# A change to a kernel

A Trainium2 kernel in Tile. Each change is traced through the code before it is run; then its result is given, and at the end why.

## The inputs

From the reference program:

~~~python
D_MODEL = 1024
BATCH = 1
SEQ = 128
DEPTH = 2
DEC_BATCH = 1
DEC_SEQ = 1024
PAST_LEN = 128
GRID_W = 64
D_FF = 4 * D_MODEL
EPS = 1e-6
D_RNN = D_MODEL // 2
RNN_BLOCKS = 8
RNN_BLOCK = D_RNN // RNN_BLOCKS
CONV_W = 4
LRU_C = 8.0
D_POOL = D_MODEL // 2
POOL_WINDOWS = (2, 4, 8, 16)
POOL_GROUP = D_POOL // len(POOL_WINDOWS)
N_HEADS = 16
QK_NOPE = 64
QK_ROPE = 32
V_HEAD = 64
Q_RANK = 384
KV_RANK = 256
ROPE_BASE = 10000.0
Q_BLOCK = 128
kernel_name = "hybrid_rglru_pool_mla_dit_step"
~~~

The reference program's inputs, by name, type and shape:

~~~text
x_prompt: float32 [1, 128, 1024]
x_sample: float32 [1, 1024, 1024]
state_l0_lru: float32 [1, 2, 512]
cache_l1_ckv: float32 [1, 128, 256]
cache_l1_kpe: float32 [1, 128, 32]
c: float32 [1, 1024]
c_ctx: float32 [1024]
l0_w_mod: float32 [1024, 6144]
l0_b_mod: float32 [6144]
l0_g_mix: float32 [1024]
l0_g_ffn: float32 [1024]
l0_w_in: float32 [1024, 1536]
l0_conv_w: float32 [4, 512]
l0_conv_b: float32 [512]
l0_lru_w_a: float32 [2, 8, 64, 64]
l0_lru_b_a: float32 [2, 512]
l0_lru_w_i: float32 [2, 8, 64, 64]
l0_lru_b_i: float32 [2, 512]
l0_lru_lam: float32 [2, 512]
l0_pool_w: float32 [4, 128, 128]
l0_pool_scale: float32 [512]
l0_w_out: float32 [1024, 1024]
l0_ffn_w1: float32 [1024, 4096]
l0_ffn_w2: float32 [4096, 1024]
l1_w_mod: float32 [1024, 6144]
l1_b_mod: float32 [6144]
l1_g_mix: float32 [1024]
l1_g_ffn: float32 [1024]
l1_w_in: float32 [1024, 672]
l1_g_q: float32 [384]
l1_w_qb: float32 [384, 1536]
l1_g_kv: float32 [256]
l1_w_kvb: float32 [256, 2048]
l1_w_out: float32 [1024, 1024]
l1_ffn_w1: float32 [1024, 4096]
l1_ffn_w2: float32 [4096, 1024]
g_final: float32 [1024]
~~~

## The kernel

This version passes the check below. Parts that the changes do not touch are left out, as marked.

~~~python
import numpy as np
import concourse.bass as bass
import concourse.tile as tile
from concourse import mybir
from concourse.masks import make_identity
F32 = mybir.dt.float32
F32R = mybir.dt.float32r
AF = mybir.ActivationFunctionType
OP = mybir.AluOpType
AX = mybir.AxisListType
PSUM = bass.MemoryType.PSUM
DRAM = bass.MemoryType.DRAM
_E = mybir.EngineType
MANUAL = {_E.PE, _E.DVE}
P = 128
D = 1024
KT = D // P
NS = 1024
NP = 128
T = NS + NP
CH = 384
NC = T // CH
SPLIT = NS - 2 * CH
Q = 288
NQ = T // Q
QS = NS - (NQ - 1) * Q
GAP = 8
TL = T + GAP
POFF = NS + GAP
LCH = [(0, 384), (384, 384), (768, 392)]
PADW = TL + 16
NK = T + NP
DFF = 4096
EPS = 1e-6
HEADS = 16
QR = 384
KVR = 256
SCALE = 96.0 ** -0.5
WINDOWS = (2, 4, 8, 16)
V_BMOD = [0, 48]
V_GMIX = [96, 112]
V_GFFN = [104, 120]
V_GFIN = 128
V_CW = 136
V_CB = 152
V_BA = 156
V_BI = 164
V_LAM = 172
V_PS = 180
V_H0 = 184
V_GQ = 192
V_GKV = 195
V_N = 200
LATE = (("A11", 0), ("A12", 1), ("S3", 5), ("A22", 4), ("S2", 3), ("S1", 6), ("S4", 2))
PLAIN = (14, 15)
SLOW = {5} | {5 + 15 * r // 2 + d for r in range(16) for d in (5, 7)}
SB, TB, GB, OB = 3, 3, 1, 1
ORDER = {"pe": "Q0 Q1 Q2 T0 T1 T2 P F", "act": "Y X H0 H1 E0 E1 E2 H2", "ve": "Y X M0 M1 M2 B L0 L1 L2"}
def body(tc, A, O):
    with tc.manual_schedule(engines={mybir.EngineType.PE}):
        emit(tc, A, O)
def emit(tc, A, O):
    nc = tc.nc
    act = nc.scalar.activation
    ve = nc.vector
    po = nc.gpsimd
    mm = nc.tensor.matmul
    def pool(name, bufs=1, side="left", space=None):
        kw = dict(name=name, bufs=bufs, reuse_waits="tile")
        if space is not None:
            kw["space"] = space
        if space != DRAM:
            kw["side"] = side
        else:
            kw.pop("reuse_waits")
        return tc.tile_pool(**kw)
    class Scope:
        def __init__(self, *a, **k):
            self.cm = pool(*a, **k)
            self.p = self.cm.__enter__()
            self.n = a[0]
            self.i = 0
        def t(self, shape, dt=F32, tag=None, bufs=None):
            self.i += 1
            nm = f"{self.n}_{tag or 't'}_{self.i}"
            kw = dict(name=nm)
            kw["tag"] = tag or nm
            if bufs is not None:
                kw["bufs"] = bufs
            return self.p.tile(list(shape), dt, **kw)
        def close(self):
            self.cm.__exit__(None, None, None)
    class Each:
        def __init__(self, name, side="left"):
            self.name, self.side, self.all = name, side, []
        def t(self, shape, dt=F32, tag=None, bufs=None):
            self.all.append(Scope(f"{self.name}{len(self.all)}", side=self.side))
            return self.all[-1].t(shape, dt, tag, bufs)
        def close(self):
            while self.all:
                self.all.pop().close()
# ... lines 102 to 107 left out
    def bank():
        return state["ps"].t([P, 512], tag="b", bufs=8)
    cond = cs.t([P, KT, 2])
    nc.sync.dma_start(cond, A["cond"])
# ... lines 112 to 126 left out
    sc_ffn = [cs.t([P, KT, 2]) for _ in range(2)]
    def split(hi, lo, src, eng=ve):
        if eng is None:
            po.tensor_scalar(hi, src, 1.0, 0.0, op0=OP.mult, op1=OP.add)
            eng = po
        else:
            act(hi, src, AF.Copy)
        eng.tensor_tensor(lo, src, hi.bitcast(F32), op=OP.subtract)
    def mm3(out, wh, wl, hh, hl, start, stop):
        mm(out, wh, hh, start=start, stop=False)
        mm(out, wh, hl, start=False, stop=False)
        mm(out, wl, hh, start=False, stop=stop)
    def load(src, cols=1024, scope=None, bufs=8):
        raw = (scope or wp).t([P, 1024], tag="at" if scope and bufs == 3 else "raw", bufs=bufs if scope else 3)
        nc.sync.dma_start(raw[:, :cols], src)
        return raw[:, :cols]
    def parts(raw, scope=None, tag="hl", bufs=3, eng=ve):
        s = scope or state["wl"]
        cols = raw.shape[-1]
        h = s.t([P, cols], F32R, tag=tag + "h", bufs=bufs)
        l = s.t([P, cols], F32R, tag=tag + "l", bufs=bufs)
        split(h, l, raw, eng=eng)
        return h, l
    def unit(src, cols=1024, scope=None, tag="hl", bufs=3, eng=ve):
        return parts(load(src, cols), scope, tag, bufs, eng)
    def mod_scale(l, which):
        o, g0, f0 = ((sc_mix, V_GMIX, 8), (sc_ffn, V_GFFN, 32))[which]
        g = vec[:, g0[l]:g0[l] + KT].unsqueeze(2).to_broadcast([P, KT, 2])
        ve.scalar_tensor_tensor(o[l], mod[l][:, f0:f0 + KT, :], 1.0, g, op0=OP.add, op1=OP.mult)
    def mod_steps(l, r, scope=None, bufs=8):
        pm = bank()
        ve.memset(pm, 0.0)
        for k in range(KT):
            raw = load(A[f"w_mod{l}"][k * P:(k + 1) * P, r * 1024:(r + 1) * 1024], scope=scope, bufs=bufs)
            for hf in range(2):
                g = 32 * (2 * (k % 2) + hf)
                mm(pm[g:g + 2, :], sil[:, k, :], raw[:, hf * 512:(hf + 1) * 512],
                   start=k < 2, stop=k >= KT - 2, tile_position=(0, g))
            yield
        row = (scope or wp).t([P, 512], tag="at" if scope and bufs == 3 else "raw", bufs=bufs if scope else 3)
        act(row, pm, AF.Copy)
        tp = bank()
# ... lines 169 to 178 left out
    def mod_slow(l, r, s, rs):
        acc = [s.t([P, CH], tag="acc", bufs=2) for _ in range(2)]
        for k in range(KT):
            if k % 3 == 0:
                raws = rs.t([P, 2, 2, Q], F32R, tag="at", bufs=3).rearrange("p a b q -> p (a b q)").bitcast(F32)
            raw = raws[:, k % 3 * CH:(k % 3 + 1) * CH]
            nc.sync.dma_start(raw, A[f"w_mod{l}"][k * P:(k + 1) * P, r * CH:(r + 1) * CH])
            for q in range(2):
                if k == 0:
                    ve.tensor_scalar(acc[q], raw, sil[:, k, q:q + 1], None, op0=OP.mult)
                else:
                    ve.scalar_tensor_tensor(acc[q], raw, sil[:, k, q:q + 1], acc[q], op0=OP.mult, op1=OP.add)
        pm = bank()
        ve.memset(pm, 0.0)
# ... lines 193 to 205 left out
    def run(*gens):
        for g in gens:
            for _ in g:
                pass
    def groups(c, ch=Q):
        cut = NS - c * ch
        return [(0, ch, 0)] if cut >= ch else [(0, cut, 0), (cut, ch, 1)]
    class Norm:
        def __init__(self, n, scope, ch=Q):
            self.n, self.s, self.ch = n, scope, ch
            self.acc, self.rs = {}, {}
        def square(self, c, x, eng=po, acc=None):
            if c not in self.acc:
                self.acc[c] = self.s.t([P, self.ch], tag="acc", bufs=2) if acc is None else acc
                act(self.acc[c], x, AF.Square)
            else:
                q = self.s.t([P, self.ch], tag="sq", bufs=2)
                act(q, x, AF.Square)
                eng.tensor_tensor(self.acc[c], self.acc[c], q, op=OP.add)
# ... lines 225 to 261 left out
    def tick(us):
        for g in list(ahead):
            g[1] -= us
            if g[1] <= 0:
                g[1] = next(g[0], None)
                if g[1] is None:
                    ahead.remove(g)
    def begin(g):
        ahead.append([g, next(g)])
    class Tail:
        def __init__(self, norm, x, apply=None, eng=lambda c, m: po, wait=(2.5,) * NQ):
            self.norm, self.x, self.apply, self.due, self.eng, self.wait = norm, x, apply, [], eng, wait
        def after(self, c, m):
            self.norm.square(c, self.x[c][:, m, :], self.eng(c, m))
            if m == KT - 1:
                begin(self.norm.stat(c, self.ready, wait=self.wait[c]))
        def ready(self, c):
            if self.apply:
                self.apply(c)
            else:
                self.due.append(c)
    def accum(x, b, m, c, gate, gap=0):
        for a, e, g in groups(c):
            o = gap if g else 0
            xv = x[c][:, m, a:e]
            done = ve.scalar_tensor_tensor(xv, b[:, a + o:e + o], gate[:, m, g:g + 1], xv, op0=OP.mult, op1=OP.add)
        return done.ins if hasattr(done, "ins") else done
    def project(u, hs, c):
        b = bank()
        wh, wl = u
        hh, hl = hs[c]
        n = hh.shape[-1]
        for k in range(KT):
            mm3(b[:, :n], wh[:, k * P:(k + 1) * P], wl[:, k * P:(k + 1) * P], hh[:, k, :], hl[:, k, :],
                k == 0, k == KT - 1)
        tick(n / 99)
        return b
    def chunk_pairs(s, n, ch=Q):
        return [(s.t([P, KT, ch], F32R), s.t([P, KT, ch], F32R)) for _ in range(n)]
    ht = Scope("ht")
    hs = chunk_pairs(ht, NC, CH)
# ... lines 303 to 307 left out
    def first_norm(c):
        for k in range(KT):
            nm.square(c, xin[c][:, k, :], eng=ve)
        yield from nm.stat(c)
        for k in range(KT):
            xv = xin[c][:, k, :]
            for a, b, g in groups(c, CH):
                ve.scalar_tensor_tensor(xv[:, a:b], xv[:, a:b], sc_mix[0][:, k, g:g + 1], nm.rs[c][:, a:b],
                                        op0=OP.mult, op1=OP.mult)
    def shifted(c):
        for k in range(KT):
            xv = xin[c][:, k, :]
            for a, b, g in groups(c, CH):
                sh = mod[0][:, k, g:g + 1]
                act(hs[c][0][:, k, a:b], xv[:, a:b], AF.Identity, bias=sh)
                ve.scalar_tensor_tensor(hs[c][1][:, k, a:b], xv[:, a:b], sh, hs[c][0][:, k, a:b].bitcast(F32),
                                        op0=OP.add, op1=OP.subtract)
    w0 = lambda m: unit(A["w_in0"][m])
    lam = vec[:, V_LAM:V_LAM + 8]
    kap = cs.t([P, 8])
# ... lines 328 to 332 left out
        ve.tensor_scalar(l2, l1, 1.0, None, op0=OP.add)
        ve.reciprocal(l3, l2)
        ve.tensor_scalar(l2, l1, -1.0, 1.0, op0=OP.mult, op1=OP.add)
        ve.tensor_tensor(l0, l2, l3, op=OP.mult)
        for _ in range(3):
            ve.tensor_tensor(l0, l0, l0, op=OP.mult)
        ve.tensor_scalar(l1, l0, 2.0, None, op0=OP.add)
        ve.reciprocal(l2, l1)
        ve.tensor_tensor(l1, l0, l2, op=OP.mult)
        ve.tensor_tensor(l2, l1, l1, op=OP.mult)
# ... lines 343 to 346 left out
        ve.tensor_tensor(l3, l3, l1, op=OP.mult)
        ve.tensor_scalar(l2, lam, -1.0, 0.0, op0=OP.mult, op1=OP.max)
        ve.scalar_tensor_tensor(kap, l3, 2.0, l2, op0=OP.mult, op1=OP.add)
        ve.tensor_scalar(kap, kap, 4.0, None, op0=OP.mult)
# ... lines 351 to 377 left out
    def evac(dst, off, b, c, f):
        act(dst[:, off + c * CH:off + c * CH + (CH if c < 2 else SPLIT)], b[:, :(CH if c < 2 else SPLIT)], f)
        if c == 2:
            act(dst[:, off + POFF:off + POFF + NP], b[:, SPLIT:CH], f)
    def pads(t, p0):
        po.memset(t[:, 0:p0], 0.0)
        po.memset(t[:, p0 + NS:p0 + POFF], 0.0)
        po.memset(t[:, p0 + TL:PADW], 0.0)
# ... lines 386 to 390 left out
    def first_units(*cm):
        for c, m in cm:
            evac(xr[m], 2, project(u3[m], hs, c), c, AF.Copy)
# ... lines 394 to 405 left out
    ns.close()
    u = w0(3)
    first_units((1, 1), (1, 2), (2, 0))
    sr = Scope("ring", side="right")
    sl = Scope("slots", side="right")
    ring = lambda: sr.t([P, TL], tag="r", bufs=8)
    cslot = lambda: sl.t([P, PADW], tag="c", bufs=3)
    pslot = lambda: sl.t([P, PADW], tag="p", bufs=3)
    def conv(m, xr):
        xc = cslot()[:, :TL]
        ve.tensor_scalar(xc, xr[:, 0:TL], vec[:, V_CW + m:V_CW + m + 1], vec[:, V_CB + m:V_CB + m + 1],
                         op0=OP.mult, op1=OP.add)
        for k in range(1, 4):
            ve.scalar_tensor_tensor(xc, xr[:, k:k + TL], vec[:, V_CW + 4 * k + m:V_CW + 4 * k + m + 1], xc,
                                    op0=OP.mult, op1=OP.add)
        return xc
    def gates(m, xc):
        xh = sl.t([P, TL], F32R, tag="xh", bufs=1)
        xl = sl.t([P, TL], F32R, tag="xl", bufs=1)
        split(xh, xl, xc)
        gh, gl = parts(load(A["w_gate"][m], 512), sl, "wg", 1)
        yield
        out = []
        for d in range(2):
            for g in range(2):
                wc = slice((2 * d + g) * P, (2 * d + g + 1) * P)
                bias = vec[:, (V_BA, V_BI)[g] + 4 * d + m:(V_BA, V_BI)[g] + 4 * d + m + 1]
                z = ring()
                for o, n in LCH:
                    b = bank()
                    mm3(b[:, :n], gh[:, wc], gl[:, wc], xh[:, o:o + n], xl[:, o:o + n], True, True)
                    act(z[:, o:o + n], b[:, :n], AF.Sigmoid, bias=bias)
                out.append(z)
        yield out
    def lru(m, xc, z):
        R, I = [z[0], z[2]], [z[1], z[3]]
        S = [ring() for _ in range(2)]
        Q = [ring() for _ in range(2)]
        for d in range(2):
            act(S[d], R[d], AF.Tanh, scale=kap[:, 4 * d + m:4 * d + m + 1])
        for d in range(2):
            act(R[d], R[d], AF.Exp, scale=kap2[:, 4 * d + m:4 * d + m + 1])
        for d in range(2):
            po.tensor_scalar(R[d], R[d], 1.0, 1.0, op0=OP.mult, op1=OP.add)
            ve.scalar_tensor_tensor(Q[d], S[d], 1.0, R[d], op0=OP.add, op1=OP.mult)
            ve.scalar_tensor_tensor(R[d], Q[d], -4.0, R[d], op0=OP.add, op1=OP.mult)
            po.tensor_scalar(Q[d], R[d], -0.5, -1.0, op0=OP.mult, op1=OP.add)
            po.tensor_tensor(I[d], I[d], xc, op=OP.mult)
        for d in range(2):
            act(S[d], S[d], AF.Sqrt)
        for d in range(2):
            ve.scalar_tensor_tensor(S[d], S[d], -0.5, R[d], op0=OP.mult, op1=OP.mult)
            ve.tensor_tensor(I[d], S[d], I[d], op=OP.mult)
            h = R[d]
            for a, e, init in ((0, NS, vec[:, V_H0 + 4 * d + m:V_H0 + 4 * d + m + 1]), (POFF, TL, 0.0)):
                r = slice(a, e) if d == 0 else slice(e - 1, a - 1 if a else None, -1)
                ve.tensor_tensor_scan(h[:, r], Q[d][:, r], I[d][:, r], init, op0=OP.mult, op1=OP.add)
        ve.tensor_copy(lst[:, m:m + 1], R[0][:, TL - 1:TL])
        ve.tensor_copy(lst[:, 4 + m:5 + m], R[1][:, POFF:POFF + 1])
        for a, e in ((0, NS), (POFF, TL)):
            ve.tensor_tensor(xr[m][:, a:e], R[0][:, a:e], R[1][:, a:e], op=OP.add)
    def rnn_out(m, y):
        act(y[:, :TL], y[:, :TL], AF.Gelu_apprx_tanh)
        for a, e in ((0, NS), (POFF, TL)):
            ve.tensor_tensor(xr[m][:, a:e], xr[m][:, a:e], y[:, a:e], op=OP.mult)
    def windows(g, pb):
        w = WINDOWS[g]
        tmp = [cslot(), cslot()]
        cur, k, n, i = pb, 1, PADW, 0
        while k < w:
            nx = tmp[i % 2]
            n -= k
            ve.tensor_tensor(nx[:, :n], cur[:, :n], cur[:, k:k + n], op=OP.add)
            cur, k, i = nx, 2 * k, i + 1
        s0 = 8 - w // 2
        for off, j in ((0, 0), (POFF, 0), (NS - 8, 8), (TL - 8, 8)):
            e = cur[:, s0 + off:s0 + off + 8]
            po.tensor_tensor(e, e, edge[:, g, j:j + 8], op=OP.mult)
        d = tmp[i % 2][:, :TL]
        ve.scalar_tensor_tensor(d, cur[:, s0:s0 + TL], 1.0 / w, pb[:, 8:8 + TL], op0=OP.mult, op1=OP.subtract)
        dh = sl.t([P, TL], F32R, tag="xh", bufs=1)
        dl = sl.t([P, TL], F32R, tag="xl", bufs=1)
        split(dh, dl, d)
        pw = parts(load(A["w_pool"][:, g * P:(g + 1) * P], P), sl, "pw", 1)
        yield
        for o, n in LCH:
            b = bank()
            mm3(b[:, :n], pw[0], pw[1],
                dh[:, o:o + n], dl[:, o:o + n], True, True)
            act(pb[:, o:o + n], b[:, :n], AF.Copy, scale=vec[:, V_PS + g:V_PS + g + 1])
        nc.sync.dma_start(pd[g][:, :NS], pb[:, :NS])
        nc.sync.dma_start(pd[g][:, NS:], pb[:, POFF:TL])
        yield
    mods = iter([s for r in (2, 3, 4, 5) for s in [(r, i) for i in range(KT + 1)]])
    mgen = {}
    def mod_bg(n):
        for _ in range(n):
            s = next(mods, None)
            if s is not None:
                if s[0] not in mgen:
                    mgen[s[0]] = mod_steps(0, s[0])
                next(mgen[s[0]])
    pd = dr.t([4, P, T])
    xcs, gl_, wnd = {}, {}, {}
    def before_gates(m):
        gl_[m] = gates(m, xcs[m])
        next(gl_[m])
    def recurrence(m):
        z = next(gl_[m])
        if m in (1, 2):
            next(wnd[4 - m])
        lru(m, xcs[m], z)
        if m < 3:
            xcs[m + 1] = conv(m + 1, xr[m + 1])
    HOOKS = {(3, 0): [(recurrence, 0), (before_gates, 1)], (10, 0): [(recurrence, 1)],
             (4, 0): [(next, 3), (before_gates, 2)], (9, 0): [(recurrence, 2)],
             (5, 0): [(next, 2), (before_gates, 3)], (8, 0): [(recurrence, 3), (next, 1)],
             (6, 0): [(next, 1), (next, 0)], (7, 0): [(next, 0)]}
    def hook(w, c):
        mod_bg(1 + (c == 2))
        for f, i in HOOKS.get((w, c), ()):
            f(wnd[i] if f is next else i)
    xcs[0] = conv(0, xr[0])
    before_gates(0)
    first_units((2, 1), (2, 2))
    order = (3, 11, 10, 4, 9, 5, 8, 6, 7)
    for i, w in enumerate(order):
        if i + 1 < len(order):
            un = w0(order[i + 1])
        else:
            us0 = [unit(A["l0_w_out"][k * P:(k + 1) * P, :]) for k in (7, 6)]
        if w == 3:
            dst, off = xr.setdefault(w, gslot()), 2
        elif w > 7:
            dst, off = pslot(), 8
            wnd[w - 8] = windows(w - 8, dst)
        else:
            dst, off = (cslot if w == 5 else pslot)(), 0
        if off:
            pads(dst, off)
        else:
            po.memset(dst[:, NS:POFF], 0.0)
        for c in range(NC):
            evac(dst, off, project(u, hs, c), c, AF.Copy)
            hook(w, c)
        if 3 < w < 8:
            rnn_out(w - 4, dst)
        u = un
    ys = xr
    mod_bg(99)
    sl.close()
    sr.close()
    ht.close()
    sw = Each("wo", "right")
    pair = lambda: (sw.t([P, D], F32R), sw.t([P, D], F32R))
    far = [pair() for _ in range(3)]
    late = [pair()]
    xs_ = Each("x")
    x = [xs_.t([P, KT, Q]) for _ in range(NQ)]
    nsc = Scope("nt")
    nm = Norm(D, nsc)
    first = []
    def ffn_up(l, f, **kw):
        return [unit(A[f"ffn1_{l}"][2 * f + j], **kw) for j in range(2)]
    def out_proj(rounds, gate, scope, tail, between, ready={}):
        for r, (ks, weights, source) in enumerate(rounds):
            us = weights()
            yt = {}
            for c in range(NQ):
                for k in ks:
                    if (k, c) in ready:
                        yt[k] = ready[k, c]
                        continue
                    yh = scope.t([P, Q], F32R, tag="yh", bufs=8)
                    yl = scope.t([P, Q], F32R, tag="yl", bufs=8)
                    for a, e, src in source(k, c):
                        split(yh[:, a:e], yl[:, a:e], src, eng=(po, ve)[k % 2])
                    yt[k] = (yh, yl)
                between(r, c)
                for m in range(KT):
                    b = bank()
                    for j, k in enumerate(ks):
                        mm3(b[:, :Q], us[j][0][:, m * P:(m + 1) * P], us[j][1][:, m * P:(m + 1) * P],
                            *yt[k], j == 0, j == len(ks) - 1)
                    tick(1.5)
                    accum(x, b, m, c, gate)
                    if r == len(rounds) - 1:
                        tail.after(c, m)
    def into(t, src, eng=ve):
        raw = load(src)
        split(t[0], t[1], raw, eng=eng)
        return t
    def right_sides(a):
        for o, p, q, op in ((2, 2, 3, OP.subtract), (3, 3, 0, OP.subtract), (0, 2, 0, OP.add), (1, 1, 0, OP.subtract)):
            po.tensor_tensor(a[:, :, o, :], a[:, :, p, :], a[:, :, q, :], op=op)
    def left_sides(quads, slots, low):
        sub = lambda o, p, q, op=OP.subtract: po.tensor_tensor(o, p, q, op=op)
        for name, _ in LATE:
            out = []
            for i, (a11, a12, a21, a22) in enumerate(quads):
                src = dict(A11=a11, A12=a12, A22=a22, S1=a11, S2=a22, S3=a21, S4=a12)[name]
                if name == "S3":
                    sub(a21, a11, a21)
                elif name == "S2":
                    sub(a22, a22, a21)
                elif name == "S1":
                    sub(a11, a22, a11, OP.add)
                elif name == "S4":
                    sub(a12, a12, a22)
                h, lo = next(slots)
                split(h, lo, src, eng=po if (name, i) in low else ve)
                out.append((h, lo))
            yield out
    def slots_of(pools):
        while True:
            for s in pools:
                h = s.t([P, 1024], F32R, tag="hlh", bufs=3 if s is state["wl"] else 2)
                lo = s.t([P, 1024], F32R, tag="hll", bufs=3 if s is state["wl"] else 2)
                for i in range(2):
                    yield h[:, i * 512:(i + 1) * 512], lo[:, i * 512:(i + 1) * 512]
    from_wp = lambda: wp.t([P, 1024], tag="raw", bufs=3)
    lone = lambda p: lambda: p.t([P, 1024], tag="raw", bufs=1)
    def down_quad(l, s, raws):
        r = [next(raws) for _ in range(2)]
        for j in range(2):
            nc.sync.dma_start(r[j], A[f"l{l}_ffn_w2"][(2 * s + j) * P:(2 * s + j + 1) * P, :])
        return r[0][:, :512], r[1][:, :512], r[0][:, 512:], r[1][:, 512:]
    def cycle(*makers):
        while True:
            for f in makers:
                yield f()
    DOWN_LOW = {(n, 1) for n, _ in LATE} | {("A12", 0), ("S4", 0)}
    def ffn(l, x, hs, hclose, tail, slow, then):
        fq = Scope(f"fq{l}", side="right")
        fw = Scope(f"fw{l}", side="right")
        fx = Scope(f"fx{l}", side="right")
        fu = Scope(f"fu{l}", side="right")
        gate = mod[l][:, 40:48, :]
        ns = DFF // 256
        four = lambda p, n=3: lambda: p.t([P, 2, 2, Q], F32R, tag="at", bufs=n)
        sg = slow(fu, fq)
        def up(s, c, w1):
            r = fu.t([P, 2, Q], tag="r", bufs=2)
            j, p = c % 2, 2 * (c % 2)
            for i in range(2):
                b = project(w1[i], hs, c)
                act(r[:, i ^ j, :], b[:, :Q], AF.Relu)
                if 8 * s + 2 * c + i in SLOW:
                    next(sg, None)
            n = 1 if j and s not in PLAIN else 2
            t = fu.t([P, 2, 2, Q], F32R, tag="ah", bufs=2)[:, :n]
            act(t[:, :, 0, :], r[:, :n, :], AF.Square)
            po.tensor_tensor(r, r, r, op=OP.mult)
            ve.tensor_tensor(t[:, :, 1, :], r[:, :n, :], t[:, :, 0, :].bitcast(F32), op=OP.subtract)
            nc.sync.dma_start(ad[s, c // 2][:, p:p + n], t.bitcast(F32))
            if s not in PLAIN:
                nc.sync.dma_start(ar[s, c // 2][:, p:p + 2], r)
        for s in range(ns):
            w1 = ffn_up(l, s) if s else [first.pop(0) for _ in range(2)]
            for c in range(NQ):
                up(s, c, w1)
        fu.close()
        hclose()
        def plain(slots, raws, ats):
            ws = []
            for s in PLAIN:
                q = down_quad(l, s, raws)
                for p, r in ((0, 2), (1, 3)):
                    w = []
                    for half in (q[p], q[r]):
                        h, lo = next(slots)
                        split(h, lo, half, eng=(po, ve)[len(w)])
                        w.append((h, lo))
                    ws.append(w)
            for c in range(NQ):
                ts = []
                p = 2 * (c % 2)
                for s in PLAIN:
                    t = next(ats)
                    nc.sync.dma_start(t.bitcast(F32), ad[s, c // 2][:, p:p + 2])
                    ts += [(t[:, i ^ c % 2, 0, :], t[:, i ^ c % 2, 1, :]) for i in range(2)]
                for m in range(KT):
                    b = bank()
                    cols = slice(m % 4 * P, (m % 4 + 1) * P)
                    for j in range(4):
                        wh, wl = ws[j][m // 4]
                        mm3(b[:, :Q], wh[:, cols], wl[:, cols], *ts[j], j == 0, j == 3)
                    tick(1.5)
                    accum(x, b, m, c, gate)
                    tail.after(c, m)
        fz = Scope(f"fz{l}", side="right")
        fb = Scope(f"fb{l}")
        fr = Scope(f"fr{l}")
        raws = cycle(*[from_wp] * 3, lone(fx), lone(fz))
        slots = slots_of([fw, fw, state["wl"], state["wl"], state["wl"]])
        ats = cycle(*[four(fq)] * 3, four(fr, 1))
        ae = Each(f"acc{l}")
        acc = {n: [ae.t([P, 4, Q]) for _ in range(2)] for n in ("A11", "S3", "A22", "S2", "S1", "S4", "A12")}
        def gated(c, half, src):
            for m in range(4):
                for a, e, q in groups(c):
                    act(src[:, m, a:e], src[:, m, a:e], AF.Copy, scale=gate[:, 4 * half + m, q:q + 1])
            xv = x[c][:, 4 * half:4 * half + 4, :]
            ve.tensor_tensor(xv, xv, src, op=OP.add)
        def collect(name, g):
            t = {n: a[g] for n, a in acc.items()}
            add = lambda e, o, p, q: e.tensor_tensor(t[o], t[p], t[q], op=OP.add)
            if name == "A12":
                add(ve, "A12", "A12", "A11")
            elif name == "S3":
                gated(2 * g, 0, t["A12"])
            elif name == "S2":
                add(ve, "S2", "S2", "A11")
                add(ve, "S3", "S3", "S2")
                add(ve, "A22", "A22", "S3")
            elif name == "S1":
                add(ve, "A11", "S3", "S1")
                add(ve, "S1", "S1", "S2")
                add(ve, "S4", "S4", "S1")
                gated(2 * g, 1, t["A22"])
            elif name == "S4":
                gated(2 * g + 1, 1, t["A11"])
                gated(2 * g + 1, 0, t["S4"])
        todo = [s for s in range(ns) if s not in PLAIN]
        for s in todo[::2]:
            end = s == todo[-2]
            cw = left_sides([down_quad(l, s + i, raws) for i in range(2)], slots, DOWN_LOW)
            right = []
            def direct(g, o):
                t = next(ats)
                nc.sync.dma_start(t.bitcast(F32), ad[s:s + 2, g, :, o, :, :].rearrange("s p h q -> p s h q"))
                return t
            begun = [direct(g, 0) for g in range(2)]
            for g in range(2):
                b = fb.t([P, 2, 4, Q], tag="b", bufs=2)
                nc.sync.dma_start(b, ar[s:s + 2, g].rearrange("s p o q -> p s o q"))
                right_sides(b)
                right.append(b)
            for name, o in LATE:
                ws = next(cw)
                for g in range(2):
                    if o > 2:
                        t = next(ats)
                        split(t[:, :, 0, :], t[:, :, 1, :], right[g][:, :, o - 3, :])
                    else:
                        t = begun[g] if o == 0 else direct(g, o)
                    for m in range(4):
                        b = bank()[:, :Q]
                        for j in range(2):
                            mm3(b, ws[j][0][:, m * P:(m + 1) * P], ws[j][1][:, m * P:(m + 1) * P],
                                t[:, j, 0, :], t[:, j, 1, :], j == 0, j == 1)
                        tick(0.8)
                        to = acc[name][g][:, m, :]
                        if s == todo[0]:
                            act(to, b, AF.Copy)
                        elif end and name == "S4":
                            accum(x, b, m, 2 * g + 1, gate)
                        else:
                            ve.tensor_tensor(to, b, to, op=OP.add)
                    if end:
                        collect(name, g)
        ae.close()
        fr.close()
        fb.close()
        fp = Scope(f"fp{l}", side="right")
        then()
        plain(slots_of([fw, state["wl"]]), raws, cycle(*[four(fq)] * 3, *[four(fp, 2)] * 2))
        for p in (fp, fz, fx, fw, fq):
            p.close()
    def enter_ffn(l, tail, hs):
        ap = lambda c: modulate(tail.norm, x, c, hs, l, True, spare=nsc)
        for c in tail.due:
            ap(c)
        tail.apply = ap
    ad = dr.t([DFF // 256, 2, P, 4, 2, Q])
    ar = dr.t([DFF // 256, 2, P, 4, Q])
    tail = Tail(nm, x, None, lambda c, m: ve, (5,) * 4)
    h0 = Each("ht0a")
    hs = chunk_pairs(h0, 2)
    bs = Scope("mix")
    def pooled(k, c):
        t = nsc.t([P, Q], tag=("xn", "sq")[k % 2], bufs=2)
        nc.sync.dma_start(t, pd[k - 4][:, c * Q:(c + 1) * Q])
        return [(0, Q, t)]
    def recurrent(k, c):
        return [(a, e, ys[k][:, c * Q + a + g * GAP:c * Q + e + g * GAP]) for a, e, g in groups(c)]
    wo = lambda k: A["l0_w_out"][k * P:(k + 1) * P, :]
    def load_x(r, c):
        if r == 0:
            for j in range(2):
                nc.sync.dma_start(x[c][:, 4 * j:4 * j + 4, :], A["x4"][c][:, 4 * j:4 * j + 4, :])
        elif c == 0:
            nc.sync.dma_start(O["lru"], lst)
        elif c == 1:
            first.extend(ffn_up(0, 0))
    out_proj([((7, 6, 5, 4), lambda: us0 + [into(late[0], wo(5)), unit(wo(4))], pooled),
              ((0, 1, 2, 3), lambda: [into(far[j], wo(j)) for j in range(3)] + [unit(wo(3))], recurrent)],
             mod[0][:, 16:24, :], bs, tail, load_x)
    bs.close()
    sw.close()
    sg.close()
    ht = Each("ht1")
    hs += chunk_pairs(ht, 2)
    enter_ffn(0, tail, hs)
    xd = dr.t([NQ, P, KT, Q])
    od = dr.t([D, T])
    rld = dr.t([HEADS, T])
    hin = []
    def spill(c):
        modulate(nm, x, c, hin, 1, False, spare=nsc)
        nc.sync.dma_start(xd[c], x[c])
    def slow(sc, rs):
        for r in range(16):
            yield from mod_slow(1, r, sc, rs)
            if r in (5, 13):
                mod_scale(1, r // 13)
    hx = Each("hin")
    def leave():
        ht.close()
        h0.close()
    ffn(0, x, hs, leave, Tail(nm, x, spill, lambda c, m: (po, ve)[c // 3], (14, 12, 10, 6)), slow,
        lambda: hin.extend(chunk_pairs(hx, 4)))
    hs = hin
    kv = Scope("kv", side="right")
    cvh = kv.t([P, 2, NK], F32R)
    cvl = kv.t([P, 2, NK], F32R)
    ld = Scope("l1", side="right")
    cqr = ld.t([P, 3, T])
    kpr = ld.t([P, T])[64:128]
    cvr = ld.t([P, 2, NK])
    nc.sync.dma_start(cvr[:, :, NS:NS + NP], A["cckv"])
    split(cvh[:, :, NS:NS + NP], cvl[:, :, NS:NS + NP], cvr[:, :, NS:NS + NP])
    nkv = Norm(KVR, nsc)
    nq = Norm(QR, nsc)
    def kv_pieces(c):
        return [(a, e, T if g else c * Q) for a, e, g in groups(c)]
    def kv_apply(c):
        for a, e, o in kv_pieces(c):
            for k in range(2):
                v = cvr[:, k, o:o + e - a]
                ve.scalar_tensor_tensor(v, v, vec[:, V_GKV + k:V_GKV + k + 1], nkv.rs[c][:, a:e],
                                        op0=OP.mult, op1=OP.mult)
                split(cvh[:, k, o:o + e - a], cvl[:, k, o:o + e - a], v, eng=po)
    def q_scaled(c):
        for k in range(3):
            v = cqr[:, k, c * Q:(c + 1) * Q]
            ve.scalar_tensor_tensor(v, v, gq[:, k:k + 1], nq.rs[c], op0=OP.mult, op1=OP.mult)
    qacc = first_kv = first_q = None
    for m0 in (0, 3):
        us = [unit(A["w_in1"][m0 + j]) for j in range(3)]
        for c in range(NQ):
            cols = slice(c * Q, (c + 1) * Q)
            for j in range(3):
                b = project(us[j], hs, c)
                if m0 == 0 and j == 0:
                    act(kpr[:, cols], b[:64, :Q], AF.Copy)
                elif m0 == 0:
                    for a, e, o in kv_pieces(c):
                        act(cvr[:, j - 1, o:o + e - a], b[:, a:e], AF.Copy)
                    nkv.square(c, cvr[:, j - 1, c * Q:(c + 1) * Q] if c < NQ - 1 else b[:, :Q])
                else:
                    act(cqr[:, j, cols], b[:, :Q], AF.Copy)
                    if c == NQ - 1 and j == 0:
                        first_kv = load(A["w_kvb"][0])
                        first_q = load(A["w_qb"][0], 768)
                        qacc = wp.t([P, 1024], tag="raw", bufs=3)[:, :Q]
                    nq.square(c, b[:, :Q], ve if c == NQ - 1 else po, qacc)
            begin(nkv.stat(c, kv_apply) if m0 == 0 else nq.stat(c, q_scaled, inplace=c == NQ - 1))
    nc.sync.dma_start(O["ckv"], cvr[:, :, T:NK])
    nc.sync.dma_start(O["kpe"], kpr[:32, NS:T])
    hx.close()
    nsc.close()
    xs_.close()
    state["wl"].close()
    ab = Each("att")
    cqh = ab.t([P, 3, T], F32R)
    cql = ab.t([P, 3, T], F32R)
    wkv, wq, vraw, vt, qt = {}, {}, {}, {}, {}
    bw, bq, bv = Scope("wkv"), Scope("wq"), Scope("vr")
    def kv_weights(g, raw, eng):
        wkv[g] = parts(raw, bw, "wkv", 1, eng)
    def q_weights(g, raw, eng):
        wq[g] = parts(raw, bq, "wq", 1, eng)
    kv_weights(0, first_kv, ve)
    q_weights(0, first_q, ve)
    state["g"] = bank
    def v_proj(q4, t):
        wh, wl = wkv[q4]
        if t == 0:
            vraw[q4] = bv.t([P, NK // P, 256], tag="vr", bufs=1)
        b = state["g"]()
        for i in range(2):
            ts_ = slice((2 * t + i) * P, (2 * t + i + 1) * P)
            for k in range(2):
                vs = slice(k * 512 + 256, k * 512 + 512)
                mm3(b[:, i * 256:(i + 1) * 256], cvh[:, k, ts_], cvl[:, k, ts_], wh[:, vs], wl[:, vs],
                    k == 0, k == 1)
        yield
        act(vraw[q4][:, 2 * t:2 * t + 2, :], b.rearrange("p (a b) -> p a b", a=2), AF.Copy)
    def v_split(h):
        src = vraw[h // 4][:, :, (h % 4) * 64:(h % 4 + 1) * 64]
        vt[h] = aw.t([P, NK // P, P], F32R, tag="v", bufs=2)
        po.tensor_scalar(vt[h][:, :, 0:64], src, 1.0, 0.0, op0=OP.mult, op1=OP.add)
        po.tensor_tensor(vt[h][:, :, 64:128], src, vt[h][:, :, 0:64].bitcast(F32), op=OP.subtract)
    def k_proj(p2, c, eng=None):
        wh, wl = wkv[p2 // 2]
        pr = 2 * (p2 % 2)
        o = slice(c * 256, (c + 1) * 256)
        b = state["g"]()
        for k in range(2):
            ws = slice(k * 512 + (p2 % 2) * P, k * 512 + (p2 % 2) * P + P)
            mm3(b[:, :256], wh[:, ws], wl[:, ws], cvh[:, k, o], cvl[:, k, o], k == 0, k == 1)
        yield
        half = [b[64 * i:64 * i + 64, :256] for i in range(2)]
        if eng is None:
            raw = aw.t([64, 2, 256], tag="qf", bufs=1)
            for i in range(2):
                act(raw[:, i, :], half[i], AF.Copy)
            half = [raw[:, i, :] for i in range(2)]
        for i in range(2):
            kh, kl = (t[0:64, o] for t in kt_[pr + i])
            split(kh, kl, half[i], eng=eng)
    def q_proj(h, c, eng=po):
        wh, wl = wq[h // 2]
        b = state["g"]()
        for k in range(3):
            ws = slice(k * 256 + (h % 2) * P, k * 256 + (h % 2) * P + P)
            mm3(b[:, :CH], wh[:, ws], wl[:, ws], cqh[:, k, c * CH:(c + 1) * CH], cql[:, k, c * CH:(c + 1) * CH],
                k == 0, k == 2)
        yield
        qf = (aw or n2).t([P, CH], tag="qf", bufs=1)
        ve.tensor_tensor(qf, b[:, :CH], tab[:, c * CH:(c + 1) * CH], op=OP.mult)
        qh = (aw or aq).t([P, CH], F32R, tag="qh", bufs=4 if aw else 1)
        ql = (aw or aq).t([P, CH], F32R, tag="ql", bufs=4 if aw else 1)
        split(qh, ql, qf, eng=eng)
        qt[h, c] = (qh, ql)
    SCH = [(0, CH, CH), (CH, CH, CH), (2 * CH, CH, CH)]
    class Block:
        def __init__(self, h, blk):
            self.h, self.blk = h, blk
            self.chunks = SCH if blk < 8 else [(NS, 256, P)]
            self.n = len(self.chunks)
            self.nks = (3, 3, 3) if blk < 8 else (1,)
            self.mx = aw.t([P, 4], tag="mx", bufs=4)
            self.sc, self.pt, self.tp = {}, {}, {}
        def score(self, i):
            o, w, u = self.chunks[i]
            q = qt[self.h, self.blk // 3]
            kk = kt_[(self.h // 2 % 2) * 2 + self.h % 2]
            qs = slice(self.blk % 3 * P, (self.blk % 3 + 1) * P)
            b = sbank("s", SB)
            mm3(b[:, :w], q[0][:, qs], q[1][:, qs], kk[0][:, o:o + w], kk[1][:, o:o + w], True, True)
            self.sc[i] = (b[:, w - u:w], u)
        def top(self, i):
            ve.tensor_reduce(self.mx[:, i:i + 1], self.sc[i][0], axis=AX.X, op=OP.max)
        def bias(self):
            self.nb = aw.t([P, 1], tag="nb", bufs=4)
            ve.tensor_reduce(self.nb, self.mx[:, 0:self.n], axis=AX.X, op=OP.max, negate=True)
        def exp(self, i):
            if i < self.n:
                v, w = self.sc[i]
                self.pt[i] = aw.t([P, CH], tag="p", bufs=5)
                act(self.pt[i][:, :w], v, AF.Exp, bias=self.nb,
                    accum_out=lsum[:, self.h, self.blk, i:i + 1])
        def transpose(self, g):
            nk = self.nks[g]
            b = sbank("t", TB)
            for i in range(nk):
                nc.tensor.transpose(b[:, i * P:(i + 1) * P], self.pt[g][:, i * P:(i + 1) * P], ident)
            self.tp[g] = b[:, :nk * P].rearrange("p (a q) -> p a q", a=nk)
        def high(self, g, hi, j):
            act(hi[g][:, :self.nks[g], j * P:(j + 1) * P], self.tp[g], AF.Copy)
        def rest(self, g, hi, lo, j):
            s_ = (slice(None), slice(0, self.nks[g]), slice(j * P, (j + 1) * P))
            ve.tensor_tensor(lo[g][s_], self.tp[g], hi[g][s_].bitcast(F32), op=OP.subtract)
# ... lines 981 to 983 left out
        def half(part):
            for k in range(nk):
                kt = k if nk > 1 else 9
                mm(b[:, :n], v[:, kt, :], part[k // 3][:, k % 3, :n],
                   start=part is hi and k == 0, stop=part is lo and k == nk - 1)
# ... lines 989 to 1011 left out
    kq = n2.t([P, NS])[64:128]
    ks = n2.t([P, NS])[64:128]
    ve.tensor_tensor(kq, kpr[:, :NS], tab[64:128, :NS], op=OP.mult)
    for r in (0, 32):
        act(ks[r:r + 32], kq[32 - r:64 - r], AF.Copy)
        nc.sync.dma_start(kp[r:r + 32, NS:NS + NP], A["ckpe"])
        ve.tensor_copy(kp[r:r + 32, T:NK], kpr[:32, NS:T])
    ve.tensor_tensor(kp[:, :NS], kq, ks, op=OP.add)
    split(kt_[0][0][64:128, :], kt_[0][1][64:128, :], kp)
    def rope_rows(j):
        for i in range(2):
            ve.tensor_copy(kt_[j][i][64:128, 0:1], kt_[0][i][64:128, 0:1].bitcast(F32))
            po.tensor_scalar(kt_[j][i][64:128, :], kt_[0][i][64:128, :].bitcast(F32), 1.0, 0.0, op0=OP.mult, op1=OP.add)
    def split_q(c):
        cols = slice(c * CH, (c + 1) * CH)
        for k in range(3):
            split(cqh[:, k, cols], cql[:, k, cols], cqr[:, k, cols], eng=(po, ve)[k % 2])
    split_q(0)
    split_q(1)
# ... lines 1031 to 1044 left out
    def sbank(tag, bufs):
        return pS.t([P, 512], tag=tag, bufs=bufs)
    state["g"] = lambda: sbank("g", GB)
    def row_sums(k):
        lt = cs.t([P, 18], tag="lt", bufs=2)
        ve.tensor_reduce(lt.rearrange("p (h b) -> p h b", h=2), lsum[:, 2 * k:2 * k + 2], axis=AX.X, op=OP.add)
        ve.reciprocal(lt, lt)
        yield
        b = state["g"]()
        nc.tensor.transpose(b[:18, :P], lt, ident)
        yield
        lrow = (of or aw).t([18, P], tag="lr", bufs=1 if of else 2)
        act(lrow, b[:18, :P], AF.Copy)
        nc.sync.dma_start(rld[2 * k:2 * k + 2, :].rearrange("h (b q) -> (h b) q", q=P), lrow)
    def plan():
        at = {(0, 0): (q_proj, 0, 1), (0, 3): (q_proj, 0, 2)}
# ... lines 1061 to 1064 left out
        for p2 in range(1, HEADS // 2):
            h = 2 * p2 - 2
            ks = ((h, 0), (h, 2), (h, 3), (h, 5), (h + 1, 0)) if p2 % 2 == 0 else (
                (h, 2), (h, 4), (h + 1, 1), (h + 1, 2), (h + 1, 5))
            for c, s in enumerate(ks):
                at[s] = (k_proj, p2, c)
            if p2 % 2 == 0:
                for t, s in enumerate(((h, 4), (h, 6), (h + 1, 1), (h + 1, 2), (h + 1, 6))):
                    at[s] = (v_proj, p2 // 2, t)
        return at
    def merge(ops, deps):
        seqs = [[t for t in o.split() if t in ops] for o in ORDER.values()]
        done = set()
        while any(seqs):
# ... lines 1079 to 1089 left out
    def normalised(k, c, f, rl, eng):
        cols = slice(c * Q, (c + 1) * Q)
        nc.sync.dma_start(f, od[k * P:(k + 1) * P, cols])
        for j in range(2):
            nc.sync.dma_start(rl[64 * j:64 * j + 64, :], rld[2 * k + j:2 * k + j + 1, cols].to_broadcast([64, Q]))
        eng.tensor_tensor(f, f, rl, op=OP.mult)
    first_heads = {}
    def prepare(k):
        f, rl = pre.t([P, Q], tag="f", bufs=1), pre.t([P, Q], F32R)
        yh = pre.t([P, Q], F32R)
        normalised(k, 0, f, rl.bitcast(F32), po)
        split(yh, rl, f, eng=po)
        first_heads[k, 0] = yh, rl
    def attention():
        nonlocal pre
        steps = [(h, blk) for h in range(HEADS) for blk in range(9)]
        at = plan()
# ... lines 1107 to 1122 left out
        for i, (h, blk) in enumerate(steps):
            if blk == 0 and h % 4 == 1 and h + 3 < HEADS:
                rk = load(A["w_kvb"][(h + 3) // 4])
            if blk == 0 and h % 2 == 0 and h + 2 < HEADS:
                rq = load(A["w_qb"][(h + 2) // 2], 768)
            nxt = Block(*steps[i + 1]) if i + 1 < len(steps) else None
            if blk == 8 or blk % 2 == 0:
# ... lines 1130 to 1222 left out
    of = Scope("of", side="right")
    bs = Scope("mix1", side="right")
    sw = Each("wo1", "right")
    far = [pair() for _ in range(3)]
    wo = lambda k: A["l1_w_out"][k * P:(k + 1) * P, :]
    def heads(k, c):
        f = of.t([P, Q], tag="of", bufs=3)
        rl = of.t([P, Q], tag="rl", bufs=3)
        normalised(k, c, f, rl, ve)
        return [(0, Q, f)]
    def load_x(r, c):
        if r == 0:
            nc.sync.dma_start(x[c], xd[c])
            if c == 0:
                run(last_sums)
        elif c == 1:
            first.extend(ffn_up(1, 0))
    out_proj([((0, 1, 2, 3), lambda: [into(early, wo(0), None)] + [unit(wo(k), eng=None) for k in (1, 2, 3)], heads),
              ((4, 5, 6, 7), lambda: [into(far[j], wo(4 + j)) for j in range(3)] + [unit(wo(7))], heads)],
             mod[1][:, 16:24, :], bs, tail, load_x, first_heads)
    sw.close()
    bs.close()
    of.close()
    pre.close()
# ... lines 1247 to 1250 left out
    def gain(c):
        for k in range(KT):
            xv = x[c][:, k, :]
            act(xv, xv, AF.Copy, scale=vec[:, V_GFIN + k:V_GFIN + k + 1])
    def finish(c):
        for k in range(KT):
            xv = x[c][:, k, :]
            (po if c == NQ - 2 or c == NQ - 1 and k in (0, 3) else ve).tensor_tensor(xv, xv, nm.rs[c], op=OP.mult)
            if k % 2:
                nc.sync.dma_start(O["y"][c][:, k - 1:k + 1, :], x[c][:, k - 1:k + 1, :])
    def done(c):
        gain(c)
        finish(c)
    class Last(Tail):
        def after(self, c, m):
            if c < NQ - 1:
                return super().after(c, m)
            xv = self.x[c][:, m, :]
            if m == 0:
                self.acc = nsc.t([P, Q], tag="acc", bufs=2)
                act(self.acc, xv, AF.Square)
                return
            q = nsc.t([P, Q], tag="sq", bufs=2)
            act(q, xv, AF.Square)
            if m < KT - 1:
                ve.tensor_tensor(self.acc, self.acc, q, op=OP.add)
                return
            gain(c)
            b = bank()[:, :Q]
            mm(b, ones, self.acc, start=True, stop=False)
            mm(b, ones, q, start=False, stop=True)
            nm.rs[c] = nsc.t([P, Q], tag="rs", bufs=2)
            act(nm.rs[c], b, AF.Sqrt, bias=epst, scale=1.0 / D)
            ve.reciprocal(nm.rs[c], nm.rs[c])
            finish(c)
# ... lines 1286 to 1296 left out
def _cols(v):
    return np.asarray(v).reshape(-1, P).T
def _units(w):
    k, m = w.shape
    return np.ascontiguousarray(w.reshape(k // P, P, m // P, P).transpose(2, 1, 0, 3).reshape(m // P, P, -1))
def layout(i):
    f = np.float32
    i = {k: np.asarray(v) for k, v in i.items()}
    A = {}
# ... lines 1306 to 1311 left out
    def put(o, a):
        a = _cols(a)
        v[:, o:o + a.shape[1]] = a
# ... lines 1315 to 1355 left out
    nope, pe = wq[..., :64], wq[..., 64:]
    parts = []
    for h in range(HEADS):
        parts.append(np.concatenate([nope[:, h], pe[:, h], pe[:, h][:, swap]], 1))
    wq = np.stack(parts, 1).reshape(3, P, HEADS // 2, 256)
    A["w_qb"] = np.ascontiguousarray(wq.transpose(2, 1, 0, 3).reshape(HEADS // 2, P, 768))
    wk = i["l1_w_kvb"].reshape(2, P, 4, 4, 2, 64)
# ... lines 1363 to 1375 left out
    A["rope"] = np.concatenate([one, cos, sin])
    return A
OUTS = {"y": (NQ, P, KT, Q), "lru": (P, 8), "ckv": (P, 2, NP), "kpe": (32, NP)}
def unlayout(r):
    y = np.asarray(r["y"]).transpose(2, 1, 0, 3).reshape(D, T).T
    lru = np.asarray(r["lru"]).T.reshape(1, 2, 512)
    ckv = np.asarray(r["ckv"]).transpose(2, 1, 0).reshape(1, NP, KVR)
    kpe = np.asarray(r["kpe"]).T[None]
    c = np.ascontiguousarray
    return c(y[None, NS:]), c(y[None, :NS]), c(lru), c(ckv), c(kpe)
def kernel(**inputs):
    import concourse.bacc as bacc
    from concourse.bass_utils import run_bass_kernel_spmd
    nc = bacc.Bacc("TRN2", target_bir_lowering=False, num_devices=1)
    arrays = {k: np.ascontiguousarray(v) for k, v in layout(inputs).items()}
    A = {k: nc.dram_tensor("in_" + k, v.shape, mybir.dt.from_np(v.dtype), kind="ExternalInput").ap()
         for k, v in arrays.items()}
    O = {k: nc.dram_tensor("out_" + k, s, F32, kind="ExternalOutput").ap() for k, s in OUTS.items()}
    with tile.TileContext(nc, schedule_with_timeline_sim=True) as tc:
        body(tc, A, O)
    r = run_bass_kernel_spmd(nc, [{"in_" + k: v for k, v in arrays.items()}], core_ids=[0])
    return unlayout({k: r.results[0]["out_" + k] for k in OUTS})
~~~

## The check

Each version is built for the chip and then run in the instruction-level simulator with its race detector on. The run must end, and the outputs must be finite and agree with the reference within bounds. A version can fail by a data race, a semaphore race, a deadlock, NaN or inf, wrong values, a read of memory that it has not written, or a refusal by the build. The simulator fills memory that was never written with NaN and refuses most reads of bytes that still belong to an earlier tile. Tile gives a tile its slot at its first write; tiles of one tag take their slots in the order in which the code first writes them, while other ready work may be reordered; a deadlock over slots is found when the kernel is built. The race detector takes semaphore waits and drains, with what follows from them, as order. Queue order serves between TensorE's matmuls and transposes, except in the row-tile case below; on another engine it does not order a compute instruction's write after an earlier compute instruction's read, whatever the distance. It also counts as data races, when nothing orders them, two engines on one PSUM bank and 32-partition quadrant, reads included; two matmuls from different row tiles of one tiling mode into one bank and quadrant; and two Pool instructions in which different Q7 cores both read or both write the same 16 partitions, the cores being counted from each operand's start partition. A wait on an engine's compute instruction covers its earlier compute instructions. Most reads of SBUF or PSUM bytes last written under another tensor's name are refused, padding included.

## Change 1, to the kernel above

~~~diff
--- before.py
+++ after.py
@@ -568,19 +568,23 @@
     def ffn_up(l, f, **kw):
         return [unit(A[f"ffn1_{l}"][2 * f + j], **kw) for j in range(2)]
     def out_proj(rounds, gate, scope, tail, between, ready={}):
+        def parted_rows(ks, source, c):
+            yt = {}
+            for k in ks:
+                if (k, c) in ready:
+                    yt[k] = ready[k, c]
+                    continue
+                yh = scope.t([P, Q], F32R, tag="yh", bufs=6)
+                yl = scope.t([P, Q], F32R, tag="yl", bufs=6)
+                for a, e, src in source(k, c):
+                    split(yh[:, a:e], yl[:, a:e], src, eng=(po, ve)[k % 2])
+                yt[k] = (yh, yl)
+            return yt
         for r, (ks, weights, source) in enumerate(rounds):
+            early_rows = parted_rows(ks, source, 0) if r == 0 else None
             us = weights()
-            yt = {}
             for c in range(NQ):
-                for k in ks:
-                    if (k, c) in ready:
-                        yt[k] = ready[k, c]
-                        continue
-                    yh = scope.t([P, Q], F32R, tag="yh", bufs=8)
-                    yl = scope.t([P, Q], F32R, tag="yl", bufs=8)
-                    for a, e, src in source(k, c):
-                        split(yh[:, a:e], yl[:, a:e], src, eng=(po, ve)[k % 2])
-                    yt[k] = (yh, yl)
+                yt = early_rows if r == c == 0 else parted_rows(ks, source, c)
                 between(r, c)
                 for m in range(KT):
                     b = bank()
@@ -591,8 +595,8 @@
                     accum(x, b, m, c, gate)
                     if r == len(rounds) - 1:
                         tail.after(c, m)
-    def into(t, src, eng=ve):
-        raw = load(src)
+    def into(t, src, eng=ve, scope=None):
+        raw = load(src, scope=scope, bufs=2)
         split(t[0], t[1], raw, eng=eng)
         return t
     def right_sides(a):
@@ -798,7 +802,7 @@
             nc.sync.dma_start(O["lru"], lst)
         elif c == 1:
             first.extend(ffn_up(0, 0))
-    out_proj([((7, 6, 5, 4), lambda: us0 + [into(late[0], wo(5)), unit(wo(4))], pooled),
+    out_proj([((7, 6, 5, 4), lambda: us0 + [into(late[0], wo(5), scope=bs), parts(load(wo(4), scope=bs, bufs=2))], pooled),
               ((0, 1, 2, 3), lambda: [into(far[j], wo(j)) for j in range(3)] + [unit(wo(3))], recurrent)],
              mod[0][:, 16:24, :], bs, tail, load_x)
     bs.close()
~~~

### Trace

1. The hunks, in order.
- `out_proj`: row splitting moves into `parted_rows(ks, source, c)`; tags `yh` and `yl` go from `bufs=8` to `bufs=6`; for `r == 0` chunk 0 is parted before `weights()`. Both layers' calls are touched.
- `into`: gains `scope=None` and calls `load(src, scope=scope, bufs=2)`.
- Layer 0's first round: `wo(5)` and `wo(4)` go through a new tag `raw`, `bufs=2`, in `bs` instead of `wp`.
- No PSUM bank, matmul, semaphore or slice is edited.

2. Arguments of `load`. The line is `(scope or wp).t([P, 1024], tag="at" if scope and bufs == 3 else "raw", bufs=bufs if scope else 3)`. With `scope=bs, bufs=2` this gives tag `raw`, two buffers, in `bs`. `Scope` defines neither `__len__` nor `__bool__`, so it is true. With `scope=None, bufs=2` it gives `wp`, tag `raw`, three buffers, exactly as other `wp` users ask. `into(early, wo(0), None)` passes `None` positionally to `eng`, which is still the third parameter. `into(far[j], wo(j))` falls back to `wp`. The lambda reads `bs` when it is called inside `out_proj`, after `bs = Scope("mix")` and before the rebinding to `"mix1"`.

3. Is `parts(load(wo(4), ...))` the same unit as before? `unit` is `parts(load(src, cols), scope, tag, bufs, eng)` with defaults `None`, `"hl"`, 3, `ve`; `parts` has the same defaults, so the result still goes to `state["wl"]`, tags `hlh` and `hll`, third after the two of `us0`. The list is 7, 6, 5, 4, matching `ks = (7, 6, 5, 4)`, so `us[j]` and `yt[k]` still pair.

4. Chunk selection. At r=0, c=0, `yt = early_rows`. At r=0, c=1, `r == c == 0` is false and `parted_rows(ks, source, 1)` runs. At r=1, c=0 it is `1 == 0`, false, so round 1 parts its own rows from `recurrent`, not the stale round 0 ones. At r=1, c=3 likewise. `parted_rows` builds a fresh `yt` each call, so no dictionary is shared.

5. Six slots, four tiles per chunk. Chunk 0 takes slots 0 to 3. Chunk 1 takes 4, 5, then 0, 1, whose owners are `yt[7]` and `yt[6]` of chunk 0. Those are read by every `m` group through `*yt[k]`, so their last reader is the m=7 group of chunk 0. Chunk 2 takes 2, 3, 4, 5: slots 2 and 3 belong to chunk 0's last two, 4 and 5 to chunk 1's first two. Round 0 ends after 16 tiles; round 1 chunk 0 starts at slot 4 and continues 5, 0, 1, again displacing only the preceding chunk or one older.

6. Can that wait close a cycle? The split of chunk 1's third tile waits for TensorE's m=7 of chunk 0. TensorE's chunk 0 needs banks, freed by `accum(x, b, m, c, gate)` of chunk 0, and `us`, written earlier. Each precedes the waiting split in code, and none needs a chunk 1 row. TensorE is in manual order, and no chunk 1 matmul is emitted among chunk 0's groups. In round 1, `tail.after` begins a `stat` generator, whose text is left out; it is driven by `tick` during the next chunk's groups, after that chunk's rows were emitted, and it concerns the previous chunk's squares. A stall is possible; a circular wait does not appear. The displacing write waits for the matmul that reads the slot, so no race arises from the smaller count.

7. Early rows before the weights, layer 0. `pooled(k, 0)` writes `nsc` tags `("xn","sq")[k % 2]`: k=7 sq, 6 xn, 5 sq, 4 xn, two of each against `bufs=2`. Their readers are the splits immediately after, which need no weight. The source `pd[k - 4]` was stored by the two `nc.sync.dma_start(pd[g]...)` lines in `windows`; all four generators are run to that point by the hooks at w=9, 5, 8, 6 and 7 (`(next, 0)` last, at `(7, 0)`). The DRAM tile tracks that read after write, and the load still follows the stores in code. In code the `pd` loads now sit ahead of the two weight loads; the stores they wait for are earlier still and do not need those weights.

8. Early rows, layer 1. `ready` is `first_heads`; present entries are taken as before. For any absent k, `heads(k, 0)` reads `od` and `rld`, with the `of` tag at three buffers. Which k are prepared is in the left-out part of `attention`. In either case the original also parted chunk 0 before `between(0, 0)`, so `run(last_sums)` keeps its side relative to these reads; only the weight loads move past them.

9. Space, layer 0. `bs` was 16 × 1152 = 18432 bytes and is now 12 × 1152 + 2 × 4096 = 22016, growth 3584. Named tiles alive there: `sw` 32768, `x` 36864, `h0` 36864, `wp` 12288, `wl` 24576, the four `xr` 18816 if each is `PADW` wide, and `bs` 22016: 184192, plus `cs` and `nsc`. The projection phase, which fitted, held `ht` 73728, ring 37120, `c` and `p` slots 28224, `xh`/`xl` 9280, `wg` 4096, `pw` 1024, `wp`, `wl`, `xr`: 209152 plus the same `cs`. The new phase is therefore 24960 bytes lower before `nsc`, whose printed tags `acc`, `sq`, `rs`, `xn` come to 8 × 1152 = 9216. Any further `nsc` tags are in left-out code, but about 15 KB of room remains. Layer 1's `bs` shrinks by 4608.

10. The bytes under the new `raw` tiles. `bs` opens after `sl`, `sr` and `ht` closed, so its range may overlay theirs; reuse is by `reuse_waits="tile"`, so the DMA waits for the earlier tiles' accessors, all of which precede it in code. Each raw is fully written (1024 columns) before `split` reads all of it. The ScalarE copy and VectorE subtract have the operand shapes that they had with the `wp` tile, in SBUF. `bs.close()` follows every reader.

11. Instruction legality. `split` with `po` touches only SBUF; the Trainium skill's PSUM page bars GpSimd from PSUM, and no PSUM operand is introduced, since `pooled`, `recurrent` and `heads` return SBUF tiles.

12. Weighing. No fault was followed to an end. The riskiest new access is the split that overwrites slot 0 for chunk 1's third row while chunk 0 still feeds TensorE; `yh = scope.t([P, Q], F32R, tag="yh", bufs=6)` makes it wait for that tile's release, and chunk 0 needs nothing behind it. The values computed are unchanged. The forecast is that the version passes, with a small residue for pool space in the left-out lines.

Verdict before the run: it passes the check (chance of passing: 88 in 100).

### Result

The version passed the check.

## Why change 1 passed

A near version deadlocked:

~~~text
DeadlockException: Deadlock detected!
Tile wl_hlh_31_2427 (needed by I-2429, InstActivation from kernel.py::133) is waiting for a slot of tag 'hlh' of pool 'wl' (bufs=3); all of that tag's slots are held by wl_hlh_25_2188, wl_hlh_27_2194, wl_hlh_29_2421.
Tile nt_sq_11_2697 (needed by I-2698, InstDMACopy from kernel.py::792) is waiting for a slot of tag 'sq' of pool 'nt' (bufs=2); all of that tag's slots are held by nt_sq_7_2559, nt_sq_9_2685.
[cut]
~~~

From that version to this one:

~~~diff
--- before.py
+++ after.py
@@ -596,6 +596,6 @@
                     if r == len(rounds) - 1:
                         tail.after(c, m)
-    def into(t, src, eng=ve):
-        raw = load(src)
+    def into(t, src, eng=ve, scope=None):
+        raw = load(src, scope=scope, bufs=2)
         split(t[0], t[1], raw, eng=eng)
         return t
@@ -803,5 +803,5 @@
         elif c == 1:
             first.extend(ffn_up(0, 0))
-    out_proj([((7, 6, 5, 4), lambda: us0 + [parts(load(wo(k), scope=bs, bufs=2)) for k in (5, 4)], pooled),
+    out_proj([((7, 6, 5, 4), lambda: us0 + [into(late[0], wo(5), scope=bs), parts(load(wo(4), scope=bs, bufs=2))], pooled),
               ((0, 1, 2, 3), lambda: [into(far[j], wo(j)) for j in range(3)] + [unit(wo(3))], recurrent)],
              mod[0][:, 16:24, :], bs, tail, load_x)
~~~

The place most easily broken is the set of `hl` slots in round 0. `parts` defaults to pool `wl`, tags `hlh`/`hll`, `bufs=3`, and `out_proj` reads all four weight units for every chunk, so none is released before round 0's last matmuls. `us0` already holds two slots. `into(late[0], wo(5), scope=bs)` splits `wo(5)` into the `sw` pair, so only `wo(4)` takes a third `hl` slot.

The near version ran `parts(load(wo(k), scope=bs, bufs=2)) for k in (5, 4)`, which makes four units live at once. Its message matches: `wl_hlh_31_2427` waits for a slot while `wl_hlh_25_2188`, `wl_hlh_27_2194` and `wl_hlh_29_2421` hold all three; likely these are the two of `us0` and `wo(5)`, with `wo(4)` waiting. The holders' readers are matmuls of groups that also need `wo(4)`, so the cycle closes. The `nt_sq_11_2697` wait likely follows, as rows back up behind matmuls that cannot run.

The rule comes from the message and the code: units live together in one tag must not exceed its `bufs`. The new `raw` tag in `bs` only stages loads, and is released once split. Layer 1's first round keeps to three units as well, with `early` as the fourth.

On a chip. No chip run of this version is shown, and a pass in the simulator leaves that open.

The trace in hindsight. The forecast was right. Step 3 decided it in part: "third after the two of `us0`" fits `bufs=3`, but the slots were not shown as the binding limit. Step 6 took `us` as "written earlier" without that count, and step 12 named the `yh` slots as riskiest, not the `hl` ones. Step 7 is false in "run to that point by the hooks at w=9, 5, 8, 6 and 7": the `pd` stores are reached at `(4, 0)`, `(5, 0)`, `(6, 0)` and `(7, 0)` for generators 3, 2, 1 and 0, so w=4, and w=10 where generator 3 is started, were left out; the conclusion stands. The other counts, 184192, 209152, 24960 and 3584 among them, recount correctly. The pass settles the doubt over space in left-out `nsc` lines (step 9) and the unseen `stat` text (step 6).

To carry over. When a weight load is rerouted in a round that holds several split units until its last matmul, count the units alive together in the destination tag against its `bufs`, separately from the staging tag.
